# A change to a kernel

A Trainium2 kernel in raw Bass. Each change is traced through the code before it is run; then its result is given, and at the end why.

## The inputs

From the reference program:

~~~python
D_MODEL = 1024
BATCH = 1
SEQ = 512
DEPTH = 2
GRID_W = 64
CTX_LEN = 256
HEAD_DIM = 64
FOURIER_GROUPS = 4
FOURIER_GROUP_DIM = 64
FOURIER_WIDTH = FOURIER_GROUPS * FOURIER_GROUP_DIM
RET_HEADS = 4
RET_DK = 64
RET_DV = 64
RET_QK_WIDTH = RET_HEADS * RET_DK
RET_WIDTH = RET_HEADS * RET_DV
RET_CHUNK = 128
ATT_HEADS = 8
ATT_KV_HEADS = 2
ATT_GROUP = ATT_HEADS // ATT_KV_HEADS
ATT_WIDTH = ATT_HEADS * HEAD_DIM
ATT_KV_WIDTH = ATT_KV_HEADS * HEAD_DIM
WINDOW = 128
ATT_BLOCK = 128
KEY_SPAN = ATT_BLOCK + 2 * WINDOW
D_MIX = FOURIER_WIDTH + RET_WIDTH + ATT_WIDTH
D_FF = 2816
N_MOD = 9
ROPE_BASE = 10000.0
ROPE_AXIS_PAIRS = HEAD_DIM // 4
NORM_EPS = 1e-6
NEG_INF = -1e30
IN_SIZES = (FOURIER_WIDTH, RET_QK_WIDTH, RET_QK_WIDTH, RET_WIDTH, RET_WIDTH, ATT_WIDTH, ATT_KV_WIDTH, ATT_KV_WIDTH)
IN_OFFSETS = tuple(int(o) for o in np.cumsum(IN_SIZES)[:-1])
D_IN = int(sum(IN_SIZES))
kernel_name = 'hybrid_fourier_retention_swa_macaron_dit'
def setup_inputs(seed: int = 0) -> dict:
    key = jax.random.key(seed)
    ks = jax.random.split(key, 16)
    nrm = jax.random.normal
    f32 = jnp.float32
    x = nrm(ks[0], (BATCH, SEQ, D_MODEL), f32)
    c = nrm(ks[1], (BATCH, D_MODEL), f32)
    ctx = nrm(ks[2], (BATCH, CTX_LEN, D_MODEL), f32)
    c_ctx = nrm(ks[3], (D_MODEL,), f32)
    norm_w = 1.0 + 0.05 * nrm(ks[4], (DEPTH, 3, D_MODEL), f32)
    w_ada = nrm(ks[5], (DEPTH, D_MODEL, N_MOD * D_MODEL), f32) * (0.5 * D_MODEL ** -0.5)
    b_ada = 0.02 * nrm(ks[6], (DEPTH, N_MOD * D_MODEL), f32)
    ffn_w_in = nrm(ks[7], (DEPTH, 2, D_MODEL, 2 * D_FF), f32) * (D_MODEL ** -0.5)
    ffn_w_out = nrm(ks[8], (DEPTH, 2, D_FF, D_MODEL), f32) * (D_FF ** -0.5)
    w_in = nrm(ks[9], (DEPTH, D_MODEL, D_IN), f32) * (D_MODEL ** -0.5)
    w_o = nrm(ks[10], (DEPTH, D_MIX, D_MODEL), f32) * (D_MIX ** -0.5)
    base_logit = jnp.asarray(np.log(2.0 ** (5.0 + np.arange(RET_HEADS)) - 1.0).astype(np.float32))
    ret_decay = base_logit[None, None, :] + 0.1 * nrm(ks[11], (DEPTH, 2, RET_HEADS), f32)
    ret_gn_w = 1.0 + 0.05 * nrm(ks[12], (DEPTH, RET_WIDTH), f32)
    attn_sink = 0.5 * nrm(ks[13], (DEPTH, ATT_HEADS), f32)
    final_norm_w = 1.0 + 0.05 * nrm(ks[14], (D_MODEL,), f32)
    return {'x': x, 'c': c, 'ctx': ctx, 'c_ctx': c_ctx, 'norm_w': norm_w, 'w_ada': w_ada, 'b_ada': b_ada,
            'ffn_w_in': ffn_w_in, 'ffn_w_out': ffn_w_out, 'w_in': w_in, 'w_o': w_o, 'ret_decay': ret_decay,
            'ret_gn_w': ret_gn_w, 'attn_sink': attn_sink, 'final_norm_w': final_norm_w}
def setup_inputs(seed=0):
    import zlib
    import numpy as np
    out = dict(_drawn_inputs(seed))
    spreads = {}
    factors = {'ret_gn_w': 8.0, 'attn_sink': 44.893}
    for name, (base, spread) in spreads.items():
        noise = np.random.default_rng([zlib.crc32(name.encode()), seed]).standard_normal(out[name].shape)
        drawn = base * np.exp(spread * noise) if base else spread * noise
        out[name] = jnp.asarray(drawn.astype(out[name].dtype))
    for name, factor in factors.items():
        out[name] = (out[name] * factor).astype(out[name].dtype)
    return out
~~~

## The kernel

This version passes the check below. Parts that the changes do not touch are left out, as marked.

~~~python
import numpy as np
import concourse.bass as bass
from concourse import mybir
from contextlib import ExitStack
P = 128
D = 1024
KD = D // P
SEQ = 512
CTX = 256
TOK = SEQ + CTX
DEPTH = 2
DFF = 2816
HALF = DFF // P // 2
NMOD = 9
MT = NMOD * KD
HD = 64
RH = 4
# ... lines 18 to 24 stand in the diff
AQ_COL = 1280
KV_HEADS = 2
GROUP = AH // KV_HEADS
# ... lines 28 to 30 left out
ADA_PIECES = 4
ADA_TILES = 2 * KD
def constants():
# ... lines 34 to 40 left out
    ident = np.eye(P)
    block = np.kron(np.eye(2), np.full((HD, HD), 1.0 / HD))
    q, k = np.arange(P)[:, None], np.arange(P)[None]
# ... lines 44 to 52 stand in the diff
    t = np.arange(SEQ)
    pos = np.where((d // 32)[:, None] == 0, t[None] // HD, t[None] % HD).astype(np.float32)
    angle = (pos * inv[d % pairs][:, None]).astype(np.float32).astype(np.float64)
# ... lines 56 to 59 left out
def transformer(nc, x, c, ctx_in, c_ctx, norm_w, w_ada, b_ada, ffn_w_in, ffn_w_out, w_in, w_o,
# ... lines 61 to 67 left out
    with ctx:
        def sem(name):
            return ctx.enter_context(nc.semaphore(name))
# ... lines 71 to 76 left out
        at = nc.sbuf_base - total
# ... lines 78 to 80 left out
        a0, x0, m0 = start["ahi"], start["xhi"], start["m"]
        def place(name, shape, dt, offset):
            return nc.alloc_sbuf_tensor_at(name, shape, dt, offset=offset)
        def sb(name, shape, dt=f32):
            return ctx.enter_context(nc.sbuf_tensor(name, shape, dt))
        h = place("h", [P, KD, TOK], f32, start["h"])
        xhi = place("xhi", [P, KD, TOK], f32r, start["xhi"])
        xlo = place("xlo", [P, KD, TOK], f32r, start["xlo"])
# ... lines 89 to 93 left out
        ada = [place(f"ada{q}", [P, ADA_TILES // ADA_PIECES, 2 * P], f32, at) for q, at in enumerate(
# ... lines 95 to 106 left out
        t0 = a0 + WIN_TILES * TOK * 4
        z = place("z", [P, WIN_TILES, TOK], f32, a0)
        dft_sb = place("dft_sb", [P, 2, SEQ // P, SEQ], f32, t0)
# ... lines 110 to 124 stand in the diff
        ak_lo = [place(f"ak_lo{v}", [P, TOK], f32r, (zt[7], m0 + 4 * TOK * 4)[v]) for v in range(KV_HEADS)]
        aq_st = [[place(f"aq_st{b}{v}", [P, TOK], f32r, ((start["ada"], start["ada"] + TOK * 4), (zt[4], zt[5]))[b][v])
                  for v in range(KV_HEADS)] for b in range(2)]
        vatt = place("vatt", [P, TOK // P, P], f32, zt[0])
        prob = place("prob", [P, 2, 640], f32, t0 + 3072)
        probT = place("probT", [P, 2, 640], f32, t0 + 3072 + 5120)
        otok = place("otok", [P, 2, P], f32, t0 + 3072 + 10240)
# ... lines 132 to 140 stand in the diff
        ident = consts[:, 0:P]
        block = consts[:, P:2 * P]
# ... lines 143 to 149 stand in the diff
        cond = sb("cond", [P, KD, 32])
        cond2 = sb("cond2", [P, ADA_TILES])
        mod = sb("mod", [P, DEPTH * MT, 2])
        acol = sb("acol", [P, KD, 2])
        gcol = sb("gcol", [P, KD, 2])
        sink = sb("sink", [P, DEPTH * AH])
# ... lines 156 to 162 stand in the diff
        den = sb("den", [P, 4])
        rden = sb("rden", [P, 4])
        fstat = sb("fstat", [P, SEQ // P])
        pg = [ctx.enter_context(nc.psum_tensor(f"pg{i}", [P, 1024], f32)) for i in range(2)]
        pn = ctx.enter_context(nc.psum_tensor("pn", [P, 1024], f32))
        p67 = ctx.enter_context(nc.psum_tensor("p67", [P, 1024], f32))
        pa = [p67[:, 0:512], p67[:, 512:1024]]
# ... lines 170 to 213 left out
        s_f2 = [sem(f"f2_done{l}") for l in range(DEPTH)]
        s_yhi = [sem(f"y_hi{l}") for l in range(DEPTH)]
# ... lines 216 to 232 stand in the diff
        s_ql = [sem(f"att_queries_lo{l}") for l in range(DEPTH)]
        s_as = [sem(f"att_scores{l}") for l in range(DEPTH)]
# ... lines 235 to 243 left out
        s_dv = sem("dve_chain")
# ... lines 245 to 304 left out
        def ada_runs(i, n):
# ... lines 306 to 310 left out
            runs, at = [], 0
            if skip:
                runs, at = [(0, 1, None, l)], 1
            while at < min(count + skip, n):
# ... lines 315 to 317 left out
                at = end
# ... lines 319 to 323 left out
        ret_blocks = TOK // P
        def att_units(l):
            blocks = range(TOK // P if l < DEPTH - 1 else SEQ // P)
# ... lines 327 to 336 stand in the diff
            lo, hi = max(n - 1, 0), min(n + 1, SEQ // P - 1)
            return lo, hi - lo + 1
# ... lines 339 to 342 left out
        def _(sp):
# ... lines 344 to 349 left out
            sp.dma_start(consts[:, :], small).then_inc(s_const, 16)
            sp.dma_start(window_sb[:, :], window).then_inc(s_const, 16)
            for tt in range(TOK // P):
                src = x[0] if tt < SEQ // P else ctx_in[0]
                r = tt * P - (0 if tt < SEQ // P else SEQ)
                sp.dma_start(xtok[:, tt, :], src[r:r + P, :]).then_inc(s_x[tt // 2], 16)
# ... lines 356 to 376 left out
            for i, (kind, l, m, hf, units, kt) in enumerate(phases):
# ... lines 378 to 439 left out
                else:
                    with sp.Fori(0, units // 2) as j:
                        for s in range(2):
                            cols = ds(j * (2 * P) + s * P, P)
                            src = [w_o[l][0:512, cols].rearrange("(k p) n -> p k n", p=P)] + [
# ... lines 445 to 456 left out
        def _(pool):
            nc.gpsimd.memset(cond[:, :, :], 0.0).then_inc(s_ones, 1)
            nc.gpsimd.memset(eps[:, :], EPS).then_inc(s_ones, 1)
            nc.gpsimd.memset(ones[:, :], 1.0).then_inc(s_ones, 1)
            def low(out, src, high):
# ... lines 462 to 475 stand in the diff
                    for half in range(2):
                        low(ak_lo[v][HD * half:HD * half + HD, :], z[own, AK_T, :], ak_hi[v][own, :]
                            ).then_inc(s_kl[l], 1)
                for t in range(GROUP):
                    for v in range(KV_HEADS):
                        own, oth = slice(HD * v, HD * v + HD), slice(HD - HD * v, 2 * HD - HD * v)
                        st = aq_st[t % 2][v]
                        pool.wait_ge(s_qh[l], KV_HEADS * t + v + 1)
                        low(st[oth, 0:tq], z[own, AQ_T + t, 0:tq], st[own, 0:tq]).then_inc(s_ql[l], 1)
        @blk.tensor
        def _(pe):
            def split_product(s, kt, i, hi, lo, t, before):
                parts = [(0, SEQ)] + ([(SEQ, TOK)] if t == TOK else [])
                last = None
# ... lines 490 to 496 left out
                last.then_inc(s_unit[s], 1)
# ... lines 498 to 598 left out
            def mix(i, l):
# ... lines 600 to 604 left out
                for tt in range(nt):
                    if tt >= 2:
                        pe.wait_ge(s_pq[l][tt % 2], tt // 2)
                    for ft in range(2):
                        last = nc.tensor.matmul(pa[tt % 2][:, ft * 256:ft * 256 + 256],
                                                z[:, F_T + ft, tt * P:(tt + 1) * P], cs64, start=True, stop=True)
                    last.then_inc(s_f1[l], 1)
                for b in range(2):
                    pe.wait_ge(s_pq[l][b], nt // 2)
                pe.wait_ge(s_dft[l], 16)
                for ft in range(2):
                    dst = (pn, pg[0])[ft]
                    for tt in range(nt):
                        for cs in range(2):
                            w = pq[:, tt, ft * 256 + cs * P:ft * 256 + cs * P + P]
                            if tt < SEQ // P:
                                last = nc.tensor.matmul(dst[:, 0:SEQ], w, dft_sb[:, cs, tt],
                                                        start=(tt == 0 and cs == 0), stop=(tt == 3 and cs == 1))
                            else:
# ... lines 624 to 675 stand in the diff
                    lo, nk = local_keys(n)
                    if q >= 2:
                        pe.wait_ge(s_p[l], q - 1)
                    if q % pair_units(l) == 0:
                        pe.wait_ge(s_ql[l], KV_HEADS * (t + 1))
                    w = aq_st[t % 2][s][:, n * P:(n + 1) * P]
                    if nk:
                        c0 = SEQ - nk * P
                        sides = ([(c0, 0)] if n > 0 else []) + ([(SEQ - P, 1)] if n < SEQ // P - 1 else [])
                        for part_, (k, first_) in enumerate(((ak_hi, True), (ak_lo, False))):
                            nc.tensor.matmul(pg[q % 2][:, c0:SEQ], w, k[s][:, lo * P:(lo + nk) * P], start=first_,
                                             stop=False, skip_group_check=True)
                        for c, side in sides:
                            nc.tensor.matmul(pg[q % 2][:, c:c + P], ident_r[:, :], window_r[:, side], start=False,
                                             stop=(c, side) == sides[-1], skip_group_check=True)
# ... lines 691 to 708 stand in the diff
                    pe.wait_ge(s_p[l], q + 1)
# ... lines 710 to 712 left out
                    for j in range(nk + 2):
                        dst = j * P if j < nb else 512 + (j - nb) * P
                        last = nc.tensor.transpose(pn[:, dst:dst + P], prob[:, q % 2, j * P:(j + 1) * P], ident)
                    last.then_inc(s_pt[l], 1)
                def att_values(q):
                    n, t, s = units[q]
                    lo, nk = local_keys(n)
                    if q == 0:
                        pe.wait_ge(s_y[l], 4)
                    pe.wait_ge(s_ptc[l], q + 1)
                    pe.wait_ge(s_ptl[l], q + 1)
                    if s == 0 and q >= 4:
                        pe.wait_ge(s_y[l], 3 + q // 2)
# ... lines 726 to 730 left out
                    last.then_inc(s_av[l], 1)
# ... lines 732 to 797 left out
        def _(act):
            chain = [0]
            def link(ins):
                chain[0] += 1
                ins.then_inc(s_ac, 1)
                act.wait_ge(s_ac, chain[0])
# ... lines 804 to 885 left out
                    decays()
# ... lines 887 to 903 stand in the diff
                                           ).then_inc(s_kh[l], 1)
                def att_queries_hi(t, v):
# ... lines 906 to 917 stand in the diff
                nc.scalar.preload_act_table_set("natural_log_exp_and_others")
                for tt in range(0, nt, 2):
# ... lines 920 to 949 stand in the diff
                att_queries_hi(0, 1)
# ... lines 951 to 953 left out
                for q in range(len(units) + 4):
                    if q < len(units):
# ... lines 956 to 965 left out
                        nc.scalar.activation(prob[:, q % 2, 0:w], pg[q % 2][:, TOK - w:TOK], ACT.Exp,
                                             bias=negm[:, b], accum_out=den[:, b]).then_inc(s_p[l], 1)
# ... lines 968 to 975 left out
                    if q >= 4 and q % 2 == 0:
# ... lines 977 to 979 left out
                        nc.scalar.copy(xhi[:, 4 + t, n * P:(n + 1) * P], pa[pr % 2][:, P:2 * P]).then_inc(s_yhi[l], 1)
# ... lines 981 to 987 stand in the diff
                t = tokens(i)
# ... lines 989 to 992 left out
                if kind == "in":
                    def step(f, nxt, jn, b):
# ... lines 995 to 1000 left out
                        nc.scalar.activation(gate[:, 0:t], pg[0][:, 0:t], ACT.Silu).then_inc(s_free[0], 1)
# ... lines 1002 to 1048 left out
        def _(dve):
            chain = [0]
            def mark(ins):
                chain[0] += 1
                ins.then_inc(s_dv, 1)
                return chain[0]
            def link(ins):
                dve.wait_ge(s_dv, mark(ins))
# ... lines 1057 to 1087 left out
            def read_first(q):
# ... lines 1089 to 1096 left out
                nc.vector.scalar_tensor_tensor(acol[:, k], mod[:, KD + 2 * q:KD + 2 * q + 2], 1.0,
                                               vecs[:, k].unsqueeze(2).broadcast_to([P, 2, 2]),
                                               ALU.add, ALU.mult).then_inc(s_coef, 1)
            def decays():
                dve.wait_ge(s_vec, 16 * 3)
                link(nc.vector.tensor_scalar(lgt[:, 1], lg[:, :], -1.0, None, ALU.mult))
                nc.vector.tensor_tensor(lgt[:, 0], lg[:, :], lgt[:, 1], ALU.max).then_inc(s_lgd, 1)
# ... lines 1104 to 1109 left out
                link(nc.vector.reciprocal(lgt[:, 0], lgt[:, 0]))
                link(nc.vector.tensor_tensor(lgt[:, 2], lgt[:, 2], lgt[:, 0], ALU.mult))
# ... lines 1112 to 1119 stand in the diff
                    n = q * (ADA_TILES // ADA_PIECES) + a
                    if n == 0:
                        dve.wait_ge(s_fold, i + (t - ADA_FIRST) // 2)
                        ins = nc.vector.tensor_scalar(part[:, :], ada[q][:, a], cond2[:, 0:1], None, ALU.mult)
                    else:
                        dve.wait_ge(s_sum, sum_value(t, i) + n)
                        ins = nc.vector.scalar_tensor_tensor(part[:, :], ada[q][:, a], cond2[:, n:n + 1], part[:, :],
# ... lines 1127 to 1133 left out
            def coefficients(m):
                b = m // 3 * MT + (m % 3 * 3 + 1) * KD
                dve.wait_ge(s_mod, (b + KD) // 2)
                nc.vector.scalar_tensor_tensor(acol[:, :, :], mod[:, b:b + KD], 1.0,
                                               vecs[:, m * KD:(m + 1) * KD].unsqueeze(2).broadcast_to([P, KD, 2]),
                                               ALU.add, ALU.mult).then_inc(s_coef, 1)
# ... lines 1140 to 1172 left out
                def low(part_, k):
                    p0, p1 = norm_parts(m)[part_]
                    v = 1 if p0 >= SEQ else 0
                    dve.wait_ge(s_xh, xn_count(m, part_, k))
                    nc.vector.scalar_tensor_tensor(xlo[:, k, p0:p1], tnorm[:, k % 4, p0:p1],
                                                   mod[:, shift + k, v:v + 1], xhi[:, k, p0:p1].bitcast(f32),
                                                   ALU.add, ALU.subtract).then_inc(s_xn, 1)
# ... lines 1180 to 1208 left out
            def add_branch(i, s, j, n):
# ... lines 1210 to 1212 left out
                for v, (p0, p1) in enumerate([(0, SEQ)] + ([(SEQ, TOK)] if t == TOK else [])):
                    hv = h[:, col, p0:p1].rearrange("p o t -> p (o t)")
                    last = nc.vector.scalar_tensor_tensor(hv, pg[s][:, p0:p1], gcol[:, col, v:v + 1].rearrange(
                        "p o v -> p (o v)"), hv, ALU.mult, ALU.add)
                last.then_inc(s_free[s], 1)
            def y_low(l, k, src, p0, p1, hi_count):
                dve.wait_ge(s_yhi[l], hi_count)
                nc.vector.tensor_sub(xlo[:, k, p0:p1], src, xhi[:, k, p0:p1].bitcast(f32)).then_inc(s_y[l], 1)
# ... lines 1221 to 1257 stand in the diff
                        dve.wait_ge(s_rr[l], p + 1)
                        link(nc.vector.tensor_tensor(o, (pg[0], p67)[p][:, 0:tq], o, ALU.mult))
                    elif stage == 1:
                        link(nc.vector.scalar_tensor_tensor(o, o, vecs[:, 64 + 2 * l + p:65 + 2 * l + p],
                                                            z[:, RG_T + p, 0:tq], ALU.mult, ALU.mult))
                    elif stage == 2:
                        link(nc.vector.tensor_copy(xhi[:, 2 + p, 0:tq], o))
# ... lines 1265 to 1295 stand in the diff
                        for stage in range(4):
                            ret_post(1, stage)
# ... lines 1298 to 1305 left out
                    if pr is not None:
                        dve.wait_ge(s_p[l], 2 * pr + 2)
                        p = slice(pr % 2 * 2, pr % 2 * 2 + 2)
                        nc.vector.tensor_tensor(rden[:, p], den[:, p], esink[:, p], ALU.add).then_inc(s_den[l], 1)
                    if q + 1 < len(units):
                        dve.wait_ge(s_dv, max_done)
# ... lines 1312 to 1444 left out
~~~

## The check

Each version is built for the chip and then run in the instruction-level simulator with its race detector on. The run must end, and the outputs must be finite and agree with the reference within bounds. A version can fail by a data race, a semaphore race, a deadlock, NaN or inf, wrong values, a read of memory that it has not written, or a refusal by the build. The simulator fills memory that was never written with NaN and refuses most reads of bytes that still belong to an earlier tile.

## Change 1, to the kernel above

~~~diff
--- before.py
+++ after.py
@@ -18,7 +18,6 @@
 AH = 8
 EPS = 1e-6
 NEG = -1e30
-U_D = 896
 WIN_TILES = 16
 F_T, RQ_T, RK_T, RV_T, RG_T, AQ_T, AK_T, AV_T = 0, 2, 4, 6, 8, 10, 14, 15
 ROPE_TILES = [2, 3, 4, 5, 10, 11, 12, 13, 14]
@@ -44,9 +43,10 @@
     small = np.concatenate([
         ident, block, ident - block,
         np.block([[c64, z], [z, c64]]), np.block([[s64, z], [z, s64]]),
-        np.tile(np.eye(32)[:, :2], (4, 1)), np.repeat(np.eye(2), HD, axis=0)], axis=1)
+        np.tile(np.eye(32)[:, :2], (4, 1)), np.repeat(np.eye(2), HD, axis=0),
+        np.where(q < HD, k + 1, P - k), P - 1 - q, q], axis=1)
     window = np.concatenate([np.where(k >= q, 0.0, NEG), np.where(k <= q, 0.0, NEG)], axis=1)
-    dist = (np.arange(U_D)[None] - 384.0) - np.arange(P)[:, None]
+    dist = k - q
     pairs = HD // 4
     inv = np.float32(10000.0) ** (-np.arange(pairs, dtype=np.float32) / np.float32(pairs))
     d = np.arange(P) % HD
@@ -110,15 +110,15 @@
         rope_sb = place("rope_sb", [P, 2, SEQ], f32, m0)
         swapped = place("swapped", [P, SEQ], f32, m0 + 2 * SEQ * 4)
         pq = place("pq", [P, TOK // P, 4 * P], f32, m0)
-        strips = [place(f"strips{hd}", [P, U_D + 640], f32, at) for hd, at in enumerate(
-            (x0 + 2 * TOK * 4, start["xlo"] + 2 * TOK * 4, t0, t0 + (U_D + 640) * 4))]
-        strip_b = place("strip_b", [P, 640], f32, x0 + 5 * TOK * 4)
         vret = place("vret", [P, TOK // P, 2 * P], f32, m0)
-        sdec = place("sdec", [P, 2, TOK], f32, m0 + 2 * TOK * 4)
-        y4 = [start["xlo"] + k * TOK * 4 for k in range(4, 8)] + [x0 + k * TOK * 4 for k in (6, 7)]
-        rk_st = [place(f"rk_st{b}", [P, TOK], f32r, y4[3 * b]) for b in range(2)]
-        rq_hi = [place(f"rq_hi{b}", [P, TOK], f32r, y4[3 * b + 1]) for b in range(2)]
-        rq_lo = [place(f"rq_lo{b}", [P, TOK], f32r, y4[3 * b + 2]) for b in range(2)]
+        xlo0 = start["xlo"]
+        kdk = place("kdk", [P, TOK // P, RH, 2, HD], f32, xlo0 + 4 * TOK * 4)
+        qd = [place(f"qd{hd}", [P, TOK], f32, x0 + k * TOK * 4) for hd, k in enumerate((2, 3, 6, 7))]
+        qdt = place("qdt", [P, RH, P], f32, start["ada"] + 2 * TOK * 4)
+        cross = place("cross", [P, TOK // P, RH * HD], f32, m0 + 2 * TOK * 4)
+        state = place("state", [P, 5, RH * HD], f32, t0 + 3072)
+        stmp = place("stmp", [P, RH * HD], f32, t0 + 3072 + 5120)
+        sdec = [place(f"sdec{b}", [P, 2, P], f32, t0 + at) for b, at in enumerate((0, 1024, 2048, 14336))]
         osq = place("osq", [P, 2, TOK], f32, x0 + 4 * TOK * 4)
         zt = [a0 + k * TOK * 4 for k in range(WIN_TILES)]
         ak_hi = [place(f"ak_hi{v}", [P, TOK], f32r, (zt[1], zt[6])[v]) for v in range(KV_HEADS)]
@@ -132,9 +132,11 @@
         wfin = place("wfin", [P, D], f32, x0)
         osb = place("osb", [P, 2, D], f32, x0 + D * 4)
         junk = place("junk", [P, D], f32, x0 + 3 * D * 4)
-        consts = sb("consts", [P, 5 * P + 4])
+        consts = sb("consts", [P, 6 * P + 6])
         fold = consts[:, 5 * P:5 * P + 2]
         halves = consts[:, 5 * P + 2:5 * P + 4]
+        qpos = consts[:, 5 * P + 4:6 * P + 4]
+        kpos = consts[:, 6 * P + 4:6 * P + 6]
         ident_r = sb("ident_r", [P, P], f32r)
         window_r = sb("window_r", [P, 2, P], f32r)
         part = sb("part", [P, 2 * P])
@@ -143,7 +145,10 @@
         center = consts[:, 2 * P:3 * P]
         cs64 = consts[:, 3 * P:5 * P]
         ones = sb("ones", [P, P])
-        dist_sb = sb("dist_sb", [P, U_D])
+        dist_sb = sb("dist_sb", [P, P])
+        dec = sb("dec", [P, RH, P])
+        kdec = sb("kdec", [P, RH, 2])
+        sdk = sb("sdk", [P, RH])
         eps = sb("eps", [P, 1])
         bias = sb("bias", [P, DEPTH * MT])
         vecs = sb("vecs", [P, 76])
@@ -156,7 +161,7 @@
         lg = sb("lg", [P, DEPTH * 2 * RH])
         lgt = sb("lgt", [P, 3, DEPTH * 2 * RH])
         nlg = sb("nlg", [P, DEPTH * 2 * RH])
-        lgb = sb("lgb", [P, 2, DEPTH * 2 * RH])
+        lgq = sb("lgq", [P, DEPTH, RH])
         mx = sb("mx", [P, 4])
         negm = sb("negm", [P, 4])
         esink = sb("esink", [P, 4])
@@ -216,17 +221,23 @@
         s_y = [sem(f"y_ready{l}") for l in range(DEPTH)]
         s_vt = [sem(f"vret_done{l}") for l in range(DEPTH)]
         s_v = [sem(f"vret_ready{l}") for l in range(DEPTH)]
-        s_st = [sem(f"strip_args{l}") for l in range(DEPTH)]
-        s_se = [sem(f"strip_exp{l}") for l in range(DEPTH)]
-        s_sr = [sem(f"strip_ready{l}") for l in range(DEPTH)]
+        s_da = sem("decay_args")
+        s_de = sem("decay_exps")
+        s_dr = sem("decay_table")
+        s_kd = sem("key_decays")
+        s_qc = [sem(f"ret_queries_copied{l}") for l in range(DEPTH)]
+        s_qd = [sem(f"ret_queries_decayed{l}") for l in range(DEPTH)]
+        s_va = sem("vatt_ready")
+        s_avt = sem("vatt_transposed")
+        s_kv = [sem(f"chunk_kv{l}") for l in range(DEPTH)]
+        s_st = [sem(f"state_ready{l}") for l in range(DEPTH)]
+        s_cr = [sem(f"cross_ready{l}") for l in range(DEPTH)]
         s_s = [sem(f"ret_scores{l}") for l in range(DEPTH)]
         s_sd = [sem(f"ret_decayed{l}") for l in range(DEPTH)]
         s_pv = [sem(f"ret_pv{l}") for l in range(DEPTH)]
         s_osq = [sem(f"ret_squares{l}") for l in range(DEPTH)]
         s_var = [sem(f"ret_var{l}") for l in range(DEPTH)]
         s_rr = [sem(f"ret_rstd{l}") for l in range(DEPTH)]
-        s_rh = [sem(f"ret_stacks_hi{l}") for l in range(DEPTH)]
-        s_rl = [sem(f"ret_stacks_lo{l}") for l in range(DEPTH)]
         s_kh = [sem(f"att_keys_hi{l}") for l in range(DEPTH)]
         s_kl = [sem(f"att_keys_lo{l}") for l in range(DEPTH)]
         s_qh = [sem(f"att_queries_hi{l}") for l in range(DEPTH)]
@@ -327,10 +338,14 @@
             return [(n, t, s) for t in range(GROUP) for n in blocks for s in range(KV_HEADS)]
         def pair_units(l):
             return len(att_units(l)) // GROUP
-        ret_steps = [(hd, jt) for hd in range(RH) for jt in range(TOK // P)]
-        ret_turns = [("scores", r) for r in range(15)] + [("variance", 0)] + [
-            ("scores", r) for r in range(15, len(ret_steps))] + [("variance", 1)]
-        RET_POST = 20
+        turn_order = [4, 5, 0, 3, 1, 2]
+        fwd, bwd = [4, 5, 0, 1, 2, 3], [5, 4, 3, 2, 1, 0]
+        def ret_turns(l):
+            order = [4, 5, 1, 2, 0, 3] if l < DEPTH - 1 else [1, 2, 0, 3]
+            return [(p, tt) for p in range(RH // 2) for tt in order]
+        def cross_count(l, tt):
+            step = max(fwd.index(tt), bwd.index(tt))
+            return 2 * step if l < DEPTH - 1 else 2 * (step - 1)
         def local_keys(n):
             if n >= SEQ // P:
                 return 0, 0
@@ -462,14 +477,15 @@
                 return nc.gpsimd.tensor_tensor(out, src, high.bitcast(f32), ALU.subtract)
             for l in range(DEPTH):
                 tq = TOK if l < DEPTH - 1 else SEQ
-                for hd in range(RH):
-                    b = hd % 2
-                    own, oth = slice(HD * b, HD * b + HD), slice(HD - HD * b, 2 * HD - HD * b)
-                    k, q = z[own, RK_T + hd // 2, :], z[own, RQ_T + hd // 2, 0:tq]
-                    pool.wait_ge(s_rh[l], hd + 1)
-                    low(rk_st[b][oth, :], k, rk_st[b][own, :]).then_inc(s_rl[l], 1)
-                    low(rq_lo[b][own, 0:tq], q, rq_hi[b][own, 0:tq]).then_inc(s_rl[l], 1)
-                    low(rq_lo[b][oth, 0:tq], q, rq_hi[b][own, 0:tq]).then_inc(s_rl[l], 1)
+                if l < DEPTH - 1:
+                    pool.wait_ge(s_f2[l], 2)
+                    nc.gpsimd.memset(cross[0:HD, fwd[0]], 0.0)
+                    nc.gpsimd.memset(cross[HD:P, bwd[0]], 0.0)
+                for s in range(5):
+                    pool.wait_ge(s_st[l], s + 1)
+                    for own, tt in ((slice(0, HD), fwd[s + 1]), (slice(HD, P), bwd[s + 1])):
+                        if tt * P < tq:
+                            nc.gpsimd.tensor_copy(cross[own, tt], state[own, s]).then_inc(s_cr[l], 1)
                 for v in range(KV_HEADS):
                     own = slice(HD * v, HD * v + HD)
                     pool.wait_ge(s_kh[l], 2 * v + 2)
@@ -624,52 +640,64 @@
                                 last = nc.tensor.matmul(dst[:, SEQ:TOK], w, dft_sb[:, cs, tt - 4, 0:SEQ:2],
                                                         start=(tt == 4 and cs == 0), stop=(tt == 5 and cs == 1))
                     last.then_inc(s_f2[l], 1)
-                for tt in range(ret_blocks):
-                    if tt >= 2:
-                        pe.wait_ge(s_v[l], tt - 1)
+                def block_transposes(a):
+                    tt = turn_order[a]
+                    if a >= 2:
+                        pe.wait_ge(s_v[l], a - 1)
                     for v in range(2):
-                        nc.tensor.matmul(pa[tt % 2][:, v * P:(v + 1) * P], z[:, RV_T + v, tt * P:(tt + 1) * P],
+                        nc.tensor.matmul(pa[a % 2][:, v * P:(v + 1) * P], z[:, RV_T + v, tt * P:(tt + 1) * P],
                                          center, start=True, stop=True)
-                    nc.tensor.transpose(pa[tt % 2][:, 2 * P:3 * P], z[:, AV_T, tt * P:(tt + 1) * P], ident
-                                        ).then_inc(s_vt[l], 1)
-                pe.wait_ge(s_v[l], ret_blocks)
-                pe.wait_ge(s_y[l], 2)
-                spare = [pg[1], pn]
-                def free_slot(turn):
-                    what, r = ret_turns[turn - 2]
-                    pe.wait_ge(s_sd[l] if what == "scores" else s_rr[l], r + 1)
-                def scores(turn, r):
-                    hd, jt = ret_steps[r]
-                    b = hd % 2
-                    if turn >= 2:
-                        free_slot(turn)
-                    if jt == 0:
-                        pe.wait_ge(s_rl[l], 3 * (hd + 1))
-                    kT = rk_st[b][:, jt * P:(jt + 1) * P]
-                    for p0, p1 in [(0, SEQ)] + ([(SEQ, TOK)] if jt >= SEQ // P and tq == TOK else []):
-                        nc.tensor.matmul(spare[turn % 2][:, p0:p1], kT, rq_hi[b][:, p0:p1], start=True, stop=False)
-                        last = nc.tensor.matmul(spare[turn % 2][:, p0:p1], kT, rq_lo[b][:, p0:p1],
-                                                start=False, stop=True)
+                    for v in range(2):
+                        last = nc.tensor.transpose(pa[a % 2][:, (v + 2) * P:(v + 3) * P],
+                                                   z[:, RK_T + v, tt * P:(tt + 1) * P], ident)
+                    last.then_inc(s_vt[l], 1)
+                def value_transposes():
+                    pe.wait_ge(s_y[l], 1)
+                    for tt in range(ret_blocks):
+                        last = nc.tensor.transpose(pn[:, tt * P:(tt + 1) * P], z[:, AV_T, tt * P:(tt + 1) * P], ident)
+                    last.then_inc(s_avt, 1)
+                def chunk_kv(s):
+                    pe.wait_ge(s_v[l], max(turn_order.index(fwd[s]), turn_order.index(bwd[s])) + 1)
+                    if s == 0:
+                        pe.wait_ge(s_va, l + 1)
+                    else:
+                        pe.wait_ge(s_st[l], s - 1)
+                    for dr, tt in enumerate((fwd[s], bwd[s])):
+                        for hd in range(RH):
+                            at = s % 2 * 512 + hd * HD
+                            last = nc.tensor.matmul(pn[HD * dr:HD * dr + HD, at:at + HD], kdk[:, tt, hd, dr],
+                                                    vret[:, tt, hd * HD:(hd + 1) * HD], start=True, stop=True)
+                    last.then_inc(s_kv[l], 1)
+                turns = ret_turns(l)
+                def scores(r):
+                    p, tt = turns[r]
+                    if r >= 2:
+                        pe.wait_ge(s_sd[l], r - 1)
+                    for b in range(2):
+                        own, at = slice(HD * b, HD * b + HD), 512 * (r % 2) + b * P
+                        last = nc.tensor.matmul(pg[1][:, at:at + P], z[own, RK_T + p, tt * P:(tt + 1) * P],
+                                                z[own, RQ_T + p, tt * P:(tt + 1) * P], start=True, stop=True)
                     last.then_inc(s_s[l], 1)
-                def variance(turn, p):
-                    free_slot(turn)
+                def values(r):
+                    p, tt = turns[r]
+                    pe.wait_ge(s_sd[l], r + 1)
+                    pe.wait_ge(s_qd[l], 2 * p + 2)
+                    pe.wait_ge(s_cr[l], cross_count(l, tt))
+                    for b in range(2):
+                        hd = 2 * p + b
+                        o = (pg[0], p67)[p][HD * b:HD * b + HD, tt * P:(tt + 1) * P]
+                        nc.tensor.matmul(o, vret[:, tt, hd * HD:(hd + 1) * HD], sdec[r % 4][:, b],
+                                         start=True, stop=False)
+                        last = nc.tensor.matmul(o, cross[:, tt, hd * HD:(hd + 1) * HD],
+                                                qd[hd][:, tt * P:(tt + 1) * P], start=False, stop=True)
+                    last.then_inc(s_pv[l], 1)
+                def variance(p):
                     pe.wait_ge(s_osq[l], p + 1)
+                    if p:
+                        pe.wait_ge(s_rr[l], p)
                     for p0, p1 in [(0, SEQ)] + ([(SEQ, TOK)] if tq == TOK else []):
-                        last = nc.tensor.matmul(spare[turn % 2][:, p0:p1], block, osq[:, p, p0:p1],
-                                                start=True, stop=True)
+                        last = nc.tensor.matmul(pn[:, p0:p1], block, osq[:, p, p0:p1], start=True, stop=True)
                     last.then_inc(s_var[l], 1)
-                def values(r):
-                    hd, jt = ret_steps[r]
-                    p0 = HD * (hd % 2)
-                    pe.wait_ge(s_sd[l], r + 1)
-                    o = (pg[0], p67)[hd // 2]
-                    w = vret[:, jt, hd * HD:(hd + 1) * HD]
-                    last = nc.tensor.matmul(o[p0:p0 + HD, 0:SEQ], w, sdec[:, r % 2, 0:SEQ],
-                                            start=(jt == 0), stop=(jt == ret_blocks - 1))
-                    if jt >= SEQ // P and tq == TOK:
-                        last = nc.tensor.matmul(o[p0:p0 + HD, SEQ:TOK], w, sdec[:, r % 2, SEQ:TOK],
-                                                start=(jt == SEQ // P), stop=(jt == ret_blocks - 1))
-                    last.then_inc(s_pv[l], 1)
                 units = att_units(l)
                 def att_scores(q):
                     n, t, s = units[q]
@@ -691,18 +719,29 @@
                     nc.tensor.matmul(pg[q % 2][:, SEQ:TOK], w, ak_hi[s][:, SEQ:TOK], start=True, stop=False)
                     nc.tensor.matmul(pg[q % 2][:, SEQ:TOK], w, ak_lo[s][:, SEQ:TOK], start=False, stop=True
                                      ).then_inc(s_as[l], 1)
-                for turn, (what, r) in enumerate(ret_turns):
-                    if what == "variance":
-                        if r == 1:
-                            values(len(ret_steps) - 1)
-                            pe.wait_ge(s_y[l], 3)
-                            pe.wait_ge(s_kl[l], 2 * KV_HEADS)
-                            att_scores(0)
-                        variance(turn, r)
-                    else:
-                        scores(turn, r)
-                        if r:
-                            values(r - 1)
+                for a in range(ret_blocks):
+                    block_transposes(a)
+                    if a == 1:
+                        value_transposes()
+                    if 2 <= a < 4:
+                        chunk_kv(a - 2)
+                chunk_kv(2)
+                scores(0)
+                scores(1)
+                chunk_kv(3)
+                chunk_kv(4)
+                pe.wait_ge(s_y[l], 2)
+                for r in range(len(turns)):
+                    if 2 <= r + 1 < len(turns):
+                        scores(r + 1)
+                    values(r)
+                    if r == nt + 1:
+                        pe.wait_ge(s_st[l], 5)
+                        variance(0)
+                pe.wait_ge(s_y[l], 3)
+                pe.wait_ge(s_kl[l], 2 * KV_HEADS)
+                att_scores(0)
+                variance(1)
                 def att_transpose(q):
                     n, t, s = units[q]
                     nk, nb = local_keys(n)[1], max(local_keys(n)[1], 1)
@@ -887,17 +926,13 @@
             def mix(i, l):
                 nt = TOK // P if l < DEPTH - 1 else SEQ // P
                 tq = nt * P
-                def ret_hi(hd):
+                def query_copies(hd):
                     b = hd % 2
-                    own, oth = slice(HD * b, HD * b + HD), slice(HD - HD * b, 2 * HD - HD * b)
-                    k, q = z[own, RK_T + hd // 2, :], z[own, RQ_T + hd // 2, 0:tq]
-                    if hd >= 2:
-                        act.wait_ge(s_s[l], ret_blocks * (hd - 1))
-                    nc.scalar.copy(rk_st[b][own, :], k)
-                    nc.scalar.copy(rq_hi[b][own, 0:tq], q)
-                    nc.scalar.copy(rq_hi[b][oth, 0:tq], q).then_inc(s_rh[l], 1)
+                    for half in range(2):
+                        last = nc.scalar.copy(qd[hd][HD * half:HD * half + HD, 0:tq],
+                                              z[HD * b:HD * b + HD, RQ_T + hd // 2, 0:tq])
+                    last.then_inc(s_qc[l], 1)
                 def att_keys_hi():
-                    act.wait_ge(s_vt[l], ret_blocks)
                     for v in range(KV_HEADS):
                         for half in range(2):
                             nc.scalar.copy(ak_hi[v][HD * half:HD * half + HD, :], z[HD * v:HD * v + HD, AK_T, :]
@@ -906,12 +941,11 @@
                     own = slice(HD * v, HD * v + HD)
                     nc.scalar.copy(aq_st[t % 2][v][own, 0:tq], z[own, AQ_T + t, 0:tq]).then_inc(s_qh[l], 1)
                 def squares(p):
-                    act.wait_ge(s_pv[l], 2 * ret_blocks * (p + 1))
+                    act.wait_ge(s_pv[l], nt * (p + 1))
                     nc.scalar.activation(osq[:, p, 0:tq], (pg[0], p67)[p][:, 0:tq], ACT.Square).then_inc(s_osq[l], 1)
                 def ret_rstd(p):
                     act.wait_ge(s_var[l], p + 1)
-                    src = (pg[1], pn)[ret_turns.index(("variance", p)) % 2]
-                    link(nc.scalar.activation(osq[:, p, 0:tq], src[:, 0:tq], ACT.Ln, bias=eps[:, :]))
+                    link(nc.scalar.activation(osq[:, p, 0:tq], pn[:, 0:tq], ACT.Ln, bias=eps[:, :]))
                     nc.scalar.activation(osq[:, p, 0:tq], osq[:, p, 0:tq], ACT.Exp, scale=-0.5).then_inc(s_rr[l], 1)
                 act.wait_ge(s_zr[l], len(ROPE_TILES))
                 act.wait_ge(s_unit[1], pair0(i) + WIN_TILES // 2)
@@ -920,30 +954,25 @@
                     act.wait_ge(s_f1[l], tt + 1)
                     length = SEQ if tt < SEQ // P else CTX
                     nc.scalar.mul(pq[:, tt], pa[0], float((length * HD) ** -0.5)).then_inc(s_pq[l][0], 1)
-                ret_hi(0)
-                ret_hi(1)
-                def strip(hd):
-                    b = l * 2 * RH + hd
-                    act.wait_ge(s_st[l], hd + 1)
-                    if hd:
-                        act.wait_ge(s_sr[l], hd)
-                    nc.scalar.activation(strips[hd][:, 0:U_D], strips[hd][:, 0:U_D], ACT.Exp)
-                    nc.scalar.activation(strips[hd][:, U_D:], dist_sb[:, 256:U_D], ACT.Exp,
-                                         bias=lgb[:, 0, b:b + 1], scale=lg[:, b:b + 1])
-                    nc.scalar.activation(strip_b[:, :], dist_sb[:, 256:U_D], ACT.Exp,
-                                         bias=lgb[:, 1, b + RH:b + RH + 1], scale=nlg[:, b + RH:b + RH + 1]
-                                         ).then_inc(s_se[l], 1)
-                strip(0)
+                for dr in range(2):
+                    b = (2 * l + dr) * RH
+                    nc.scalar.activation(kdec[:, :, dr], lg[:, b:b + RH], ACT.Exp, scale=kpos[:, dr:dr + 1])
+                nc.scalar.activation(sdk[:, :], lgq[:, l], ACT.Exp, scale=float(P)).then_inc(s_kd, 1)
+                for hd in range(RH):
+                    nc.scalar.activation(qdt[:, hd], qpos, ACT.Exp, scale=lgq[:, l, hd:hd + 1])
+                query_copies(0)
+                act.wait_ge(s_da, l + 1)
+                nc.scalar.activation(dec[:, :, :], dec[:, :, :], ACT.Exp).then_inc(s_de, 1)
+                for hd in range(1, RH):
+                    query_copies(hd)
                 for ft in range(2):
                     act.wait_ge(s_f2[l], ft + 1)
                     nc.scalar.copy(xhi[:, ft, 0:tq], (pn, pg[0])[ft][:, 0:tq]).then_inc(s_yhi[l], 1)
-                    if ft == 0:
-                        strip(1)
+                act.wait_ge(s_avt, l + 1)
+                nc.scalar.copy(vatt[:, 0:4].rearrange("p a b -> p (a b)"), pn[:, 0:SEQ])
+                nc.scalar.copy(vatt[:, 4:6].rearrange("p a b -> p (a b)"), pn[:, SEQ:TOK]).then_inc(s_va, 1)
+                act.wait_ge(s_vt[l], ret_blocks)
                 att_keys_hi()
-                strip(2)
-                ret_hi(2)
-                strip(3)
-                ret_hi(3)
                 squares(0)
                 ret_rstd(0)
                 att_queries_hi(0, 0)
@@ -981,7 +1010,7 @@
                     at = q % pair_units(l) - 2
                     if q // pair_units(l) + 1 < GROUP and 0 <= at < KV_HEADS:
                         if q == 2:
-                            act.wait_ge(s_rl[l], 3 * RH)
+                            act.wait_ge(s_s[l], len(ret_turns(l)))
                         act.wait_ge(s_as[l], q)
                         att_queries_hi(q // pair_units(l) + 1, at)
             for i, (kind, l, m, hf, units, kt) in enumerate(phases):
@@ -1112,8 +1141,10 @@
                 link(nc.vector.tensor_tensor(lgt[:, 2], lgt[:, 2], lgt[:, 1], ALU.mult))
                 link(nc.vector.scalar_tensor_tensor(lg[:, :], lg[:, :], 0.0, lgt[:, 2], ALU.min, ALU.subtract))
                 link(nc.vector.tensor_scalar(nlg[:, :], lg[:, :], -1.0, None, ALU.mult))
-                link(nc.vector.tensor_scalar(lgb[:, 0], lg[:, :], float(CTX), None, ALU.mult))
-                link(nc.vector.tensor_scalar(lgb[:, 1], lg[:, :], float(SEQ), None, ALU.mult))
+                for l in range(DEPTH):
+                    for dr in range(2):
+                        own, b = slice(HD * dr, HD * dr + HD), (2 * l + dr) * RH
+                        link(nc.vector.tensor_copy(lgq[own, l], lg[own, b:b + RH]))
             def sum_ada(t, i, q):
                 dve.wait_ge(s_ada[q], i * 32 + (16 * (t - ADA_FIRST) + 32))
                 for a in range(ADA_TILES // ADA_PIECES):
@@ -1221,37 +1252,69 @@
             def mix(i, l):
                 nt = TOK // P if l < DEPTH - 1 else SEQ // P
                 tq = nt * P
-                def strip_slopes(hd):
-                    b = l * 2 * RH + hd
-                    link(nc.vector.tensor_scalar(strips[hd][:, 0:U_D], dist_sb[:, :], nlg[:, b + RH:b + RH + 1],
-                                                 None, ALU.mult))
-                def strip_args(hd):
-                    b = l * 2 * RH + hd
-                    nc.vector.scalar_tensor_tensor(strips[hd][:, 0:U_D], dist_sb[:, :], lg[:, b:b + 1],
-                                                   strips[hd][:, 0:U_D], ALU.mult, ALU.min).then_inc(s_st[l], 1)
-                def strip_sum(hd):
-                    dve.wait_ge(s_se[l], hd + 1)
-                    nc.vector.tensor_tensor(strips[hd][:, 384:512], strips[hd][:, 384:512], ident, ALU.add)
-                    nc.vector.tensor_tensor(strips[hd][:, U_D:], strips[hd][:, U_D:], strip_b[:, :], ALU.add
-                                            ).then_inc(s_sr[l], 1)
+                def decay_args():
+                    for hd in range(RH):
+                        b = (2 * l + 1) * RH + hd
+                        done = mark(nc.vector.tensor_scalar(dec[:, hd], dist_sb[:, :], nlg[:, b:b + 1], None, ALU.mult))
+                    dve.wait_ge(s_dv, done)
+                    for hd in range(RH):
+                        b = 2 * l * RH + hd
+                        last = nc.vector.scalar_tensor_tensor(dec[:, hd], dist_sb[:, :], lg[:, b:b + 1], dec[:, hd],
+                                                              ALU.mult, ALU.min)
+                    last.then_inc(s_da, 1)
+                def query_decay(hd):
+                    dve.wait_ge(s_qc[l], hd + 1)
+                    q = qd[hd][:, 0:tq].rearrange("p (c t) -> p c t", t=P)
+                    nc.vector.tensor_tensor(q, q, qdt[:, hd].unsqueeze(1).broadcast_to([P, nt, P]), ALU.mult
+                                            ).then_inc(s_qd[l], 1)
+                def decay_table():
+                    dve.wait_ge(s_de, l + 1)
+                    nc.vector.tensor_tensor(dec[:, :, :], dec[:, :, :],
+                                            ident.unsqueeze(1).broadcast_to([P, RH, P]), ALU.add).then_inc(s_dr, 1)
+                def block_copies(a):
+                    tt = turn_order[a]
+                    dve.wait_ge(s_vt[l], a + 1)
+                    nc.vector.tensor_copy(vret[:, tt], pa[a % 2][:, 0:256])
+                    if a == 0:
+                        dve.wait_ge(s_kd, l + 1)
+                    kT = pa[a % 2][:, 256:512].rearrange("p (h d) -> p h d", h=RH)
+                    nc.vector.tensor_tensor(kdk[:, tt], kT.unsqueeze(2).broadcast_to([P, RH, 2, HD]),
+                                            kdec[:, :, :].unsqueeze(3).broadcast_to([P, RH, 2, HD]), ALU.mult
+                                            ).then_inc(s_v[l], 1)
+                def next_state(s):
+                    new = state[:, s]
+                    kv = pn[:, s % 2 * 512:s % 2 * 512 + 256]
+                    if s:
+                        dve.wait_ge(s_st[l], s)
+                        old = state[:, s - 1].rearrange("p (h d) -> p h d", h=RH)
+                        link(nc.vector.tensor_tensor(stmp[:, :].rearrange("p (h d) -> p h d", h=RH), old,
+                                                     sdk[:, :].unsqueeze(2).broadcast_to([P, RH, HD]), ALU.mult))
+                    dve.wait_ge(s_kv[l], s + 1)
+                    if s:
+                        nc.vector.tensor_tensor(new, kv, stmp[:, :], ALU.add).then_inc(s_st[l], 1)
+                    else:
+                        nc.vector.tensor_copy(new, kv).then_inc(s_st[l], 1)
+                turns = ret_turns(l)
+                def decayed(r):
+                    p, tt = turns[r]
+                    dve.wait_ge(s_s[l], r + 1)
+                    if r >= 4:
+                        dve.wait_ge(s_pv[l], r - 3)
+                    src = pg[1][:, r % 2 * 512:r % 2 * 512 + 256].rearrange("p (b c) -> p b c", b=2)
+                    nc.vector.tensor_tensor(sdec[r % 4][:, :, :], src, dec[:, 2 * p:2 * p + 2], ALU.mult
+                                            ).then_inc(s_sd[l], 1)
                 for tt in range(1, nt, 2):
                     dve.wait_ge(s_f1[l], tt + 1)
                     length = SEQ if tt < SEQ // P else CTX
                     nc.vector.tensor_scalar(pq[:, tt], pa[1], float((length * HD) ** -0.5), None, ALU.mult
                                             ).then_inc(s_pq[l][1], 1)
-                strip_slopes(0)
-                strip_args(0)
-                strip_slopes(1)
-                strip_args(1)
-                strip_sum(0)
+                decay_args()
+                query_decay(0)
+                decay_table()
+                for hd in range(1, RH):
+                    query_decay(hd)
                 for ft in range(2):
                     y_low(l, ft, (pn, pg[0])[ft][:, 0:tq], 0, tq, ft + 1)
-                    if ft == 0:
-                        strip_sum(1)
-                for tt in range(ret_blocks):
-                    dve.wait_ge(s_vt[l], tt + 1)
-                    nc.vector.tensor_copy(vret[:, tt], pa[tt % 2][:, 0:256])
-                    nc.vector.tensor_copy(vatt[:, tt], pa[tt % 2][:, 256:384]).then_inc(s_v[l], 1)
                 def ret_post(p, stage):
                     o = osq[:, p, 0:tq]
                     if stage == 0:
@@ -1265,31 +1328,24 @@
                     else:
                         nc.vector.tensor_sub(xlo[:, 2 + p, 0:tq], o, xhi[:, 2 + p, 0:tq].bitcast(f32)
                                              ).then_inc(s_y[l], 1)
-                for hd in range(RH):
-                    dve.wait_ge(s_sr[l], hd + 1)
-                    for jt in range(ret_blocks):
-                        r = hd * ret_blocks + jt
-                        src = (pg[1], pn)[ret_turns.index(("scores", r)) % 2]
-                        dve.wait_ge(s_s[l], r + 1)
-                        if r >= 2:
-                            dve.wait_ge(s_pv[l], r - 1)
-                        if jt < SEQ // P:
-                            g = strips[hd][:, 384 - jt * P:384 - jt * P + SEQ]
-                        else:
-                            c0 = U_D + P * (1 - (jt - 4))
-                            g = strips[hd][:, c0:c0 + SEQ]
-                            if tq == TOK:
-                                g0 = 384 - (jt - 4) * P
-                                nc.vector.tensor_tensor(sdec[:, r % 2, SEQ:TOK], src[:, SEQ:TOK],
-                                                        strips[hd][:, g0:g0 + CTX], ALU.mult)
-                        nc.vector.tensor_tensor(sdec[:, r % 2, 0:SEQ], src[:, 0:SEQ], g, ALU.mult
-                                                ).then_inc(s_sd[l], 1)
-                        if hd == 0 and jt < 4:
-                            (strip_slopes, strip_args)[jt % 2](2 + jt // 2)
-                        if hd == 1 and jt in (0, 4):
-                            strip_sum(2 + jt // 4)
-                        if RET_POST <= r < RET_POST + 4:
-                            ret_post(0, r - RET_POST)
+                for a in range(3):
+                    block_copies(a)
+                next_state(0)
+                block_copies(3)
+                next_state(1)
+                block_copies(4)
+                block_copies(5)
+                next_state(2)
+                dve.wait_ge(s_dr, l + 1)
+                decayed(0)
+                next_state(3)
+                decayed(1)
+                next_state(4)
+                for r in range(2, len(turns)):
+                    decayed(r)
+                    if r >= len(turns) - 2:
+                        for stage in range(2):
+                            ret_post(0, 2 * (r - len(turns) + 2) + stage)
                 units = att_units(l)
                 for q in range(-1, len(units) + 3):
                     if q == 1:
~~~

### Trace

1. The diff, hunk by hunk:
- Constants: `U_D` goes. `small` gains 128+2 columns. `dist` becomes `k - q`, [128,128].
- Placement: strips, `strip_b`, `rk_st`, `rq_hi` and `rq_lo` go. `kdk`, `qd`, `qdt`, `cross`, `state`, `stmp` and four `sdec` arrive.
- Small SBUF: `consts`, `dist_sb`, `dec`, `kdec`, `sdk`, `lgq`.
- Semaphores: `s_se`, `s_sr`, `s_rh`, `s_rl` go. `s_da`, `s_de`, `s_dr`, `s_kd`, `s_qc`, `s_qd`, `s_va`, `s_avt`, `s_kv`, `s_cr` arrive, and `s_st` changes meaning.
- Schedule tables: `turn_order`, `fwd`, `bwd`, `ret_turns`, `cross_count`.
- Pool: stack residuals become memsets and state copies into `cross`.
- PE: block/value transposes, `chunk_kv`, new `scores`, `values`, `variance`. Banks in `pa`, `pn`, `pg[1]`, `pg[0]`, `p67`.
- ACT: decays, query copies, `vatt`. DVE: decay table, `block_copies`, `next_state`, `decayed`.

2. Constants and space. Columns: 5·128, then fold 2, halves 2, `qpos` 128 and `kpos` 2, giving 6P+6, with `qpos` at 5P+4. These agree. SBUF change in bytes: consts +520, `dist_sb` −3072, `dec` +2048, `kdec` +32, `sdk` +16, lgb to lgq −96. The net is −552, so space does not grow.

3. Is the mathematics the same? `dist_sb[j,i] = i-j`, and `min(lg_f·d, -lg_b·d)` picks the forward exponent for d>0 and the backward one for d<0. On the diagonal exp(0)=1 plus `ident` gives 2, as the old strip did. A forward cross term is (i+1)+(127−j) and a backward one (128−i)+j; both match the distances. `state = old·exp(128·lg)+kv` follows. `fwd` [4,5,0,1,2,3] puts context at distance i+256−j. `bwd` [5,4,3,2,1,0] puts it at j+512−i. Those are the old strip biases of `CTX` and `SEQ`. Values agree.

4. Byte ranges. `kdk` is 6·512·4 = 12288 bytes, exactly xlo tiles 4–7. `qd` takes xhi tiles 2, 3, 6, 7; `osq` keeps 4, 5. `vret` is m0..6144, `cross` m0+6144..12288, and `ak_lo1` starts at m0+12288. `state` is t0+3072..8192, `stmp` to 9216; `sdec` takes 0..3072 and 14336..15360, inside `dft_sb`'s 16384. `qdt` begins at ada+6144, where `aq_st[0][1]` ends. The extent of the ada region and when its DMAs run are in lines left out, so that part is not judged.

5. Is `pq` still being read when `cross` is written? In layer 0 Pool does `pool.wait_ge(s_f2[l], 2)` first. In layer 1 Pool's first wait is `s_st`, which DVE raises after both `y_low`, behind `s_yhi` and `s_f2`. `dft_sb` is covered the same way before `state` and `sdec`.

6. PE now reads z tiles RK and RQ directly. Is the rotation finished by then? PE passed `s_pq[l][0] >= nt // 2`; ACT raises it only after `act.wait_ge(s_zr[l], len(ROPE_TILES))`. Ordered.

7. Transposes and chunk states by hand. `block_transposes(2)` needs s_v 1. `chunk_kv(0)` needs s_v 2 and s_va. `chunk_kv(1)` needs s_v 2, `chunk_kv(2)` s_v 4 and s_st 1, `chunk_kv(3)` s_v 6 and s_st 2, `chunk_kv(4)` s_st 3. DVE runs copies 0–2, state 0, copy 3, state 1, copies 4–5, state 2, `decayed(0)`, state 3, `decayed(1)`, state 4. State 0 needs the value transposes (s_y 1) and ACT's copy. ACT reaches it through `s_da` and `s_f2`, neither needing a state. `decayed(0)` needs `scores(0)`, issued after `chunk_kv(2)`. No cycle.

8. `pn` banks. Bank s%2 is rewritten after s_st ≥ s−1, so the read two steps earlier is done. For s=0 and 1, `s_va` covers both ACT reads. `variance(0)` waits s_st 5, and `variance(1)` waits s_rr 1. The later attention transposes follow the old order on `pn`.

9. `cross_count`. Layer 0: tt=4 has step 1, count 2; tt=3 has step 5, count 10; Pool makes ten increments. Layer 1: s=0 targets tiles 5 and 4, both skipped; s=1..4 give eight, and tt=3 asks 2·(5−1)=8. A tile with step k needs copies through s=k−1, which is that count. The layer-0 memsets carry no increment. They cover forward tile 4 and backward tile 5, and later counted copies use the same cores, each of which runs its share in sequence by the GPSIMD page of the Trainium skill. `values` is therefore ordered behind them.

10. Decay inputs. `decay_args` marks its four products and waits the last before reading them. `s_da`, `s_de` and `s_dr` chain DVE, ACT, DVE. `kdec` and `sdk` are ready by `s_kd`, waited in copy 0. `qdt` precedes the `s_qc` increment. ACT reads `lg` and `lgq` with no wait of its own beyond `s_zr`, `s_unit[1]` and `s_f1`; the call of `decays` and the rope steps are left out, so that link is not visible.

11. Operand forms. `kdk`'s multiply has one PSUM input and one SBUF input, with three free dims (4,2,64). `next_state` likewise has one PSUM input. Pool touches only SBUF. No DVE instruction has SBUF inputs in different quadrants.

12. Scores. For b=0 and b=1 the operands start at partitions 0 and 64, so these are two row tiles, and both write `pg[1]` at 512·(r%2)+128·b, one bank and the same quadrants. The PSUM page of the Trainium skill says different row tiles must not access a bank at once, and that on silicon such a pair raises a collision. Does that fail here? The columns are disjoint, and the tensor engine page says matmuls start and finish in program order, so no bytes race. A check that models row-tile overlap would refuse it; the printed lines do not show one. This remains the open risk, repeated in every turn.

13. Other reuse. `scores(r)` waits s_sd r−1 for the same half of `pg[1]`. `sdec[r % 4]` waits s_pv r−3. In `values` each start/stop pair closes before the next start in those quadrants; b=1 uses partitions 64–127. `ret_post(0)` stage 2 overwrites `qd[0]` after s_rr 1, which follows s_pv nt. `values` first writes `pg[0]` after s_y 2.

14. Tail. In layer 0, `variance(0)` falls at r=7 and DVE blocks on s_rr after `decayed(10)`, whose scores precede it. In layer 1 it falls at r=5 and DVE blocks after `decayed(6)`; `scores(6)` is issued earlier in that same trip. The wait `s_s >= len(ret_turns(l))` protects RK tiles 4 and 5 from `aq_st[1]`. `prob` overwrites `state` only after s_as, behind PE's full `s_cr` wait. `vatt` is ordered by PE's `s_va` wait.

15. Weighing. No certain fault is found: waits and counts balance and the arithmetic matches. The riskiest new access is the pair of row-tile writes into one `pg[1]` bank, closed for bytes by in-order matmuls and disjoint columns, with DVE reading only after `last.then_inc(s_s[l], 1)`. Next come `qdt`'s place in the ada region and the unseen link to `lgq`. The forecast is a pass; if it fails, a bank conflict or a race on `qdt` is likeliest.

Verdict before the run: it passes the check (chance of passing: 72 in 100).

### Result

The version failed with a data race.

~~~text
PsumBankConflict: PSUM bank conflict (core 0): PE WRITE(pg1) and the earlier PE WRITE(pg1) both use PSUM bank 2, partitions 0-31, and nothing orders them: the earlier instruction is PE instruction #4178 and engine PE is only synchronized with PE instructions through #4153. PSUM collision: two Tensor Engine matmuls from different row tiles (stationary operands at SBUF partitions 0 and 64, tiling mode 64x128) write the same PSUM bank quadrant (partitions 0-127 and 0-127) without ordering. The PE array runs different row tiles of one tiling mode concurrently; on trn2 this is NRT error 1004 (PSUM_COLLISION) at 4 or more fp32 columns per matmul and silently wrong sums at 1-2 columns.
Prior Instruction I-2623 :  PE Matmult out=[dt.float32@pg1_set:[[1024, 128], [1, 128]]] in=[dt.float32@z_73_set+2048:[[12288, 64], [1, 128]], dt.float32@z_73_set+3584:[[12288, 64], [1, 128]]] start_tensor_calc=True stop_tensor_calc=True tile_size=(64, 128) tile_position=(0, 0) 
Current Instruction I-2624 :  PE Matmult out=[dt.float32@pg1_set+128:[[1024, 128], [1, 128]]] in=[dt.float32@z_73_set+788480:[[12288, 64], [1, 128]], dt.float32@z_73_set+790016:[[12288, 64], [1, 128]]] start_tensor_calc=True stop_tensor_calc=True tile_size=(64, 128) tile_position=(64, 0)  update:S[ret_scores0]++1
~~~

## Trying a fix

Step 12 found it. I-2623 and I-2624 are the b=0 and b=1 matmuls of `scores(0)`: row tiles (0, 0) and (64, 0), columns 0 and 128 of `pg1`, both bank 2. Each row tile needs its own bank, and both banks must be read before the next turn.

~~~diff
--- before.py
+++ after.py
@@ -672,8 +672,8 @@
                 def scores(r):
                     p, tt = turns[r]
-                    if r >= 2:
-                        pe.wait_ge(s_sd[l], r - 1)
+                    if r:
+                        pe.wait_ge(s_sd[l], r)
                     for b in range(2):
-                        own, at = slice(HD * b, HD * b + HD), 512 * (r % 2) + b * P
+                        own, at = slice(HD * b, HD * b + HD), 512 * b
                         last = nc.tensor.matmul(pg[1][:, at:at + P], z[own, RK_T + p, tt * P:(tt + 1) * P],
                                                 z[own, RQ_T + p, tt * P:(tt + 1) * P], start=True, stop=True)
@@ -1301,5 +1301,5 @@
                     if r >= 4:
                         dve.wait_ge(s_pv[l], r - 3)
-                    src = pg[1][:, r % 2 * 512:r % 2 * 512 + 256].rearrange("p (b c) -> p b c", b=2)
+                    src = pg[1][:, :].rearrange("p (b c) -> p b c", b=2)[:, :, 0:P]
                     nc.vector.tensor_tensor(sdec[r % 4][:, :, :], src, dec[:, 2 * p:2 * p + 2], ALU.mult
                                             ).then_inc(s_sd[l], 1)
~~~

Row tile 0 now writes only the first bank of `pg[1]` and row tile 64 only the second. `scores(r)` waits for `decayed(r - 1)`, so PE never writes a bank DVE reads. `scores(1)` needs `decayed(0)`, which precedes `next_state(3)` and needs only `scores(0)`; no cycle forms. Later waits need turns already issued. Left are `qdt`, the uncounted Pool memsets and the unseen link to `lgq`, all reached after the failure or hidden by it. Chance of passing: 77 in 100.

The patched version passed the check.

The pass confirms the cure of the bank conflict; the patched version was not run on a chip. "Each row tile needs its own bank" is one choice: a completion wait between the two matmuls would also order them. "Needs only `scores(0)`" is false: `decayed(0)` also waits on `s_dr`, behind `next_state(2)`. "All reached after the failure or hidden by it" is false in part: PE passes the `s_va` wait of `chunk_kv(0)` before `scores(0)`, and by then ACT has written `qdt` and read `lgq` for layer 0. The patch gives up the two-turn buffering of `pg[1]`. `chunk_kv(3)` now sits behind `decayed(0)`; moving `scores(1)` past `chunk_kv(4)` would avoid that.

## Why change 1 failed

The deciding rule is on the PSUM page of the Trainium skill: two TensorE writes from different row tiles of one tiling mode must not be in one bank and quadrant at once, disjoint columns included. Before the change, `scores` took its stationary from all 128 rows of `rk_st[b]`, so it had no row tiles. A chip would be harmed: the page gives error 1004 at 4 or more columns, and these matmuls have 128.

The trace in hindsight. Step 12 went wrong. It found the pair and cited the right rule, then set it aside with "The columns are disjoint, and the tensor engine page says matmuls start and finish in program order, so no bytes race". The hazard is simultaneous access to a bank, so separate bytes do not help. In-order start and finish does not prevent overlap: the same tensor engine page shows row tiles running concurrently, starting about 4 ns apart.

Step 12 was right that the printed lines do not show a check that models row-tile overlap; the run shows that the race detector covers it. Step 15 repeated the mistake as "closed for bytes", and its statement that no certain fault was found is false, since the pair recurs on every turn without a wait. Step 14 says of `decayed(10)` "whose scores precede it"; read, like its layer 1 sentence, as before `variance(0)`, that is wrong. `scores(10)` is issued in trip 9, after `variance(0)` in trip 7. No deadlock follows, because `variance(0)` is already issued when DVE blocks on `s_rr`. The counts in steps 2, 7 and 9 hold for the version that failed. The `qdt` placement raised in steps 4 and 15 is unchanged in the patched version, which passed.

To carry over. When matmuls contract over fewer than 128 rows and their operands start at different partitions, such as 64-row halves at 0 and 64, they are different row tiles. Check that such matmuls, where they share one tiling mode, write different PSUM banks or different 32-partition quadrants, or that a wait or an explicit drain orders the later one after the earlier one's completion. Disjoint columns and in-order issue do not make them safe.
